# A change to a kernel

A Trainium2 kernel in raw Bass. Each change is traced through the code before it is run; then its result is given, and at the end why.

## The inputs

From the reference program:

~~~python
D_MODEL = 1024
BATCH = 1
SEQ = 256
DEPTH = 2
D_MIX = D_MODEL
HEAD_DIM = 64
A_HEADS = 4
A_WIDTH = A_HEADS * HEAD_DIM
A_CHUNK = 128
B_HEADS = 8
B_DK = 64
B_DV = 64
B_WIDTH = B_HEADS * B_DV
B_CONV = 4
B_CHUNK = 64
C_HEADS = 4
C_DK = 32
C_DV = 64
C_KEY = C_HEADS * C_DK
C_WIDTH = C_HEADS * C_DV
C_RANK = 16
C_TAU = 16.0
C_CHUNK = 64
D_FF = 2816
ALPHA = (2.0 * DEPTH) ** 0.25
BETA_INIT = (8.0 * DEPTH) ** -0.25
EPS = 1e-5
SPLITS = (A_WIDTH, A_WIDTH,
          3 * B_WIDTH, B_WIDTH, B_HEADS, B_HEADS,
          C_KEY, C_KEY, C_WIDTH, C_WIDTH, C_RANK)
D_IN = sum(SPLITS)
DEPTH_2 = 1
MIX_WIDTH = D_MODEL
A_WIDTH_2 = MIX_WIDTH // 2
B_WIDTH_2 = MIX_WIDTH - A_WIDTH_2
A_HEADS_2 = A_WIDTH_2 // HEAD_DIM
B_HEADS_2 = B_WIDTH_2 // (2 * HEAD_DIM)
DIL_PATTERNS = ((128, 1), (512, 4), (2048, 16))
BAND_BLOCK = 128
Q_BLOCK = 128
N_EXPERTS = 32
TOP_K = 4
D_FF_2 = D_MODEL
SWIGLU_LIMIT = 7.0
SWIGLU_ALPHA = 1.702
MOE_BLOCK = 128
RMS_EPS = 1e-6
def setup_inputs(seed=0):
    out = dict(first_inputs(seed))
    for name, value in second_inputs(seed + 1).items():
        if name != "x":
            out[name + "_2"] = value
    return out
def setup_inputs(seed=0):
    import zlib
    import numpy as np
    out = dict(_drawn_inputs(seed))
    spreads = {}
    factors = {'sgu_ln_g': 5.6,
     'sgu_ln_b': 8.0,
     'gla_gate_up': 2.705,
     'gla_gate_b': 5.015,
     'gla_norm_g': 2.787,
     'norm1_g_2': 3.433,
     'a_q_norm_g_2': 8.0,
     'a_k_norm_g_2': 8.0,
     'b_q_norm_g_2': 6.852,
     'b_k_norm_g_2': 6.672,
     'lambda_q1_2': 62.232,
     'lambda_k1_2': 200.0,
     'lambda_q2_2': 3.185,
     'diff_norm_g_2': 4.298,
     'b_router_2': 17.279,
     'b_gate_up_2': 38.856,
     'b_down_2': 48.944,
     'norm2_g_2': 2.814}
    for name, (base, spread) in spreads.items():
        noise = np.random.default_rng([zlib.crc32(name.encode()), seed]).standard_normal(out[name].shape)
        drawn = base * np.exp(spread * noise) if base else spread * noise
        out[name] = jnp.asarray(drawn.astype(out[name].dtype))
    for name, factor in factors.items():
        out[name] = (out[name] * factor).astype(out[name].dtype)
    return out
~~~

## The kernel

This version passes the check below. Parts that the changes do not touch are left out, as marked.

~~~python
import math
from contextlib import ExitStack
import concourse.bass as bass
from concourse import mybir
F32 = mybir.dt.float32
ALU = mybir.AluOpType
ACT = mybir.ActivationFunctionType
# ... lines 8 to 14 stand in the diff
PASSES = ((0, 0), (0, 1), (1, 0))
NEVER = -1e30
def ds1(i):
    return bass.ds(i, 1)
class Words:
    def __init__(self, memory, start, end):
        self.memory, self.at, self.end = memory, start, end
    def take(self, n):
        a = self.at
        self.at += n
        assert self.at <= self.end, (self.at, self.end)
        return self.memory[:, a:a + n]
    def rest(self):
        return Words(self.memory, self.at, self.end)
class Chain:
    def __init__(self, engine, sem):
        self.engine, self.sem, self.n = engine, sem, 0
# ... lines 32 to 49 left out
class Chip:
    def __init__(self, nc, D, T):
        self.nc, self.D, self.T = nc, D, T
        self.KD, self.NT = D // P, T // P
        self.words = 53120
        words = 1900 + (2 * self.NT + 2) * D + self.KD * T + RING * SLOT
        at = -(-nc.sbuf_base // 32) * 32
        self.memory = nc.alloc_sbuf_tensor("memory", [P, words], F32)
        self.rounded = nc.alloc_sbuf_tensor_at("memory_rounded", [P, words], F32R, offset=at)
        self.psum = nc.alloc_psum_tensor("banks", [P, 8, 512], F32)
# ... lines 60 to 64 left out
        self.later = w.take(P)
# ... lines 66 to 79 left out
        self.xT = w.take(self.KD * T).rearrange("p (k t) -> p k t", k=self.KD)
# ... lines 81 to 83 left out
        self.tmp = w.take(self.NT * D).rearrange("p (t d) -> p t d", t=self.NT)
# ... lines 85 to 90 left out
        self.once = semaphores(nc, "once", EXTRA)
    def slot(self, n):
        return n % RING
    def arrived(self, pe, n):
        pe.wait_ge(self.full[self.slot(n)], 16 * (n // RING + 1))
    def issue(self, sp, loads, lo, hi):
        for n in range(lo, min(hi, len(loads))):
            if n >= RING:
                sp.wait_ge(self.used, n - RING + 1)
            src = loads[n]
            dst = self.ring[:, self.slot(n), 0:src.shape[1] * src.shape[2]]
            sp.dma_start(dst.rearrange("p (a b) -> p a b", a=src.shape[1]), src)\
              .then_inc(self.full[self.slot(n)], 16)
def fill(chip, bank, n):
    for _ in range(n):
# ... lines 106 to 143 left out
    for tt in range(chip.NT):
# ... lines 145 to 149 left out
def post_norm(chip, s, gamma_beta, y_done, skip, eps, free_bank, between):
    nc, D = chip.nc, chip.D
    H = D // 2
    x, tmp, st, gbT = chip.x, chip.tmp, chip.stats, chip.gbT
# ... lines 154 to 176 left out
        def last_blocks(tt, lo=4, hi=8):
# ... lines 178 to 199 left out
        for tt in range(2):
# ... lines 201 to 238 left out
def ffn_phase(chip, s, spent, l, loads, base, F, FT, gamma_beta, skip, room, b_ada, rows_before, mod_before, on_gpsimd=None, columns=()):
    nc, D, KD, NT = chip.nc, chip.D, chip.KD, chip.NT
    STEPS, C = F // FT, FT // P
    gate, hidden = (chip.tmp[:, i, :].rearrange("p (t n) -> p t n", t=NT)[:, :, 0:FT] for i in range(2))
# ... lines 243 to 248 left out
    psum = chip.psum
# ... lines 250 to 262 left out
    first = range(2, 5)
# ... lines 264 to 276 left out
    with nc.Block() as block:
# ... lines 278 to 294 left out
        def _(pe):
            def gate_up_plain(tt):
                for q in range(2):
# ... lines 298 to 300 left out
                    rows = chip.ring[:, chip.slot(n), :].rearrange("p (k n) -> p k n", k=KD)
# ... lines 302 to 305 left out
            def gate_up(ft, tt):
# ... lines 307 to 310 left out
                for k in range(KD):
                    for xp, wp in PASSES:
                        rows = pairs[:, ft % 2, wp, :, :].rearrange("p q (k n) -> p q k n", k=KD)[:, :, k, :]
# ... lines 314 to 317 left out
            def turn(ft):
                pe.wait_ge(s["hidden"], NT * ft + NT)
                if ft >= 2:
                    pe.wait_ge(s["hidden_low"], ft - 1)
                for tt in range(NT):
                    for c in range(C):
                        j = tt * C + c
                        m = nc.tensor.transpose(psum[:, TURN + ft % 2, j * P:j * P + P],
                                                hidden[:, tt, c * P:c * P + P], chip.ident)
                m.then_inc(s["turned"], 1)
            def product(ft, tt, c, hp, wp, h):
                rows = down_rows[:, ft % 2, wp, :].rearrange("p (c n) -> p c n", c=C)
# ... lines 330 to 337 left out
            def down(ft):
                pe.wait_ge(s["hidden_low"], ft + 1)
                pe.wait_ge(chip.used, base + load_y(ft) + 1)
                last = ft == STEPS - 1
# ... lines 342 to 378 left out
        def _(act):
# ... lines 380 to 391 left out
            for ft in range(STEPS):
                silu(ft, 1)
                tiles = of_step(ft)
# ... lines 395 to 410 left out
        def _(dve):
# ... lines 412 to 425 left out
            def product(ft, tt):
# ... lines 427 to 438 left out
            for ft in range(STEPS):
                product(ft, 1)
                tiles = of_step(ft)
# ... lines 442 to 460 left out
def masks(chip, pool, chain):
    nc = chip.nc
    keep_where = nc.gpsimd.affine_select
    for m in (chip.chunk, chip.chunk_ones, chip.later):
        last = nc.gpsimd.memset(m, 1.0)
    chain(last)
    for m, cols in ((chip.chunk.rearrange("p (c n) -> p c n", c=2), 64), (chip.chunk_ones, P)):
        chain(keep_where(out=m, in_=m, compare_op=ALU.is_ge, fill=0.0, base=0,
                         pattern=[[-64, 2], [0, cols]], channel_multiplier=1))
        chain(keep_where(out=m, in_=m, compare_op=ALU.is_ge, fill=0.0, base=63,
                         pattern=[[64, 2], [0, cols]], channel_multiplier=-1))
    chain(nc.gpsimd.tensor_copy(chip.chunk_col, chip.chunk[:, 0:P:64]))
    chain(keep_where(out=chip.incl, in_=chip.chunk, compare_op=ALU.is_ge, fill=0.0, base=0,
                     pattern=[[1, P]], channel_multiplier=-1))
    chain(keep_where(out=chip.later, in_=chip.chunk, compare_op=ALU.is_gt, fill=0.0, base=0,
                     pattern=[[-1, P]], channel_multiplier=1))
# ... lines 477 to 491 left out
        chain(keep_where(out=m, in_=m, compare_op=ALU.is_ge, fill=0.0, base=0,
                         pattern=[[-2 * half, P // (2 * half)], [0, half]], channel_multiplier=1))
        chain(keep_where(out=m, in_=m, compare_op=ALU.is_ge, fill=0.0, base=half - 1,
                         pattern=[[2 * half, P // (2 * half)], [0, half]], channel_multiplier=-1))
# ... lines 496 to 498 left out
    chain(keep_where(out=m, in_=m, compare_op=ALU.is_ge, fill=0.0, base=0,
                     pattern=[[-32, 4], [0, 64]], channel_multiplier=1))
    chain(keep_where(out=m, in_=m, compare_op=ALU.is_ge, fill=0.0, base=31,
                     pattern=[[32, 4], [0, 64]], channel_multiplier=-1))
def constants(chip, s, x_in, c_in, loads):
    nc, NT = chip.nc, chip.NT
    c_rows = chip.norm_gb[0:8, 0, 0:P]
    with nc.Block() as block:
# ... lines 507 to 535 left out
        def block_of(tt, j):
            return (chip.xT[:, 4 * j:4 * j + 4, tt * P:tt * P + P],
                    chip.psum[:, 2 * tt + j, :].rearrange("p (k n) -> p k n", k=4))
# ... lines 539 to 554 left out
A_W, B_W, C_K, C_V = 256, 512, 128, 256
QKV0, Z0, M0, D_IN = 512, 2048, 2560, 3360
MT = (D_IN - M0) // 2
WIN_TILES = [("tokens", M0, MT), ("tokens", M0 + MT, MT),
# ... lines 559 to 562 left out
H_A, H_Z, H_M = 0, 512, 1024
H_COL = {M0: H_M, M0 + MT: H_M + MT, 0: H_A, Z0: H_Z}
BETA, DECAY, CQ, CK, CV, CR, CG = (H_M + v for v in (0, 8, 16, 144, 272, 528, 784))
# ... lines 566 to 576 left out
    for _, c0, n in WIN_TILES:
# ... lines 578 to 581 left out
def mix_phase(chip, s, spent, l, loads, base, par, gamma_beta, skip, room, rows_before, mod_before):
    nc, D, KD, NT = chip.nc, chip.D, chip.KD, chip.NT
    psum, ident = chip.psum, chip.ident
# ... lines 585 to 620 left out
    S = w.take(512).rearrange("p (b g v) -> p b g v", b=2, g=4)
# ... lines 622 to 627 left out
    rows, parT = w.take(P), w.take(52)
    bpar, gnorm = take3(2, 8), take3(2, 64)
    gate_up, gate_b, glowT = w.take(P), w.take(P), take3(NT, P)
    sp, spa, lg = take3(NT, 136), take3(NT, 136), take3(NT, 136)
# ... lines 632 to 646 left out
    with nc.Block() as block:
# ... lines 648 to 691 left out
        def _(pe):
# ... lines 693 to 746 left out
            def cumulate():
                pe.wait_ge(s["lg"], 1)
                for tt in range(NT):
                    bank = psum[:, 7 - tt, :]
# ... lines 751 to 985 left out
        def _(act):
            copy, func = nc.scalar.copy, nc.scalar.activation
            def evac(n):
                t, half = divmod(n, 2)
                kind, c0, cols = WIN_TILES[t]
# ... lines 991 to 1112 left out
        def _(dve):
# ... lines 1114 to 1173 left out
            def squares(tt):
# ... lines 1175 to 1177 left out
            def gated(tt):
# ... lines 1179 to 1182 left out
                gate = h[:, tt, H_Z:H_Z + 512].rearrange("p (g o v) -> p o g v", g=4, o=2)
                tt_op(gate, gate, split_heads(ob[:, tt, :, :]), ALU.mult).then_inc(s["b_out"], 1)
            def spatial_norm():
                dve.wait_ge(s["sgu_dev"], 1)
                for tt in range(NT):
                    v, st = h[:, tt, A_W:2 * A_W], sgst[:, tt, :]
# ... lines 1189 to 1273 left out
            for tt in range(NT):
# ... lines 1275 to 1277 left out
                gate = h[:, tt, CR:CR + 256].rearrange("p (h v) -> p h v", h=4)
# ... lines 1279 to 1350 left out
NE, TOP = 32, 4
# ... lines 1352 to 1368 left out
        self.acc = w.take(chip.NT * chip.D).rearrange("p (t d) -> p t d", t=chip.NT)
WIDE = 3 * P
N_OUT = 4
UNITS = 24
STEPS = 4
ALL = 2 * STEPS
def gate_up_pair(w_gate_up, e, j):
    return w_gate_up[0:1, ds1(e), 2 * j * P:2 * j * P + 2 * P, :].rearrange("a e (p c) n -> (a e p) (c n)", p=P)
def gate_up_rows(w_gate_up, e, k):
    j, c = divmod(k, 2)
    return gate_up_pair(w_gate_up, e, j)[:, c * SLOT:c * SLOT + SLOT]
def down_quad(w_down, e, j):
    return w_down[0:1, ds1(e), 4 * j * P:4 * j * P + 4 * P, :].rearrange("a e (p c) n -> (a e p) (c n)", p=P)
# ... lines 1382 to 1390 stand in the diff
def attend_loads(chip, w_in, w_out):
    project = [w_in[0:1, half * 4 * P:(half + 1) * 4 * P, t * 512:(t + 1) * 512]
               .rearrange("a (k p) n -> p (a k) n", p=P) for t in range(6) for half in range(2)]
    output = [w_out[0:1, 2 * P * i:2 * P * i + 2 * P, :].rearrange("a (k p) n -> p (a k) n", p=P)
              for i in range(N_OUT)]
    return project, output
SPLIT_WORDS = 4 * SLOT
PARTS_WORDS = SPLIT_WORDS + 2 * SLOT
class AttendRoom:
    def __init__(self, chip, parts, later, words, routed):
# ... lines 1401 to 1403 left out
        self.gate1 = self.b_down = chip.norm_gb[:, 0, :]
        w = Words(words, 0, words.shape[1])
        take3 = lambda a, b: w.take(a * b).rearrange("p (a b) -> p a b", a=a)
        self.proj = take3(chip.NT, 3072)
        self.gatesT = w.take(chip.T)
        at = w.at
# ... lines 1410 to 1415 left out
        last = words[:, at + 2 * SLOT:at + 3 * SLOT]
# ... lines 1417 to 1422 left out
        self.st, self.hst = w.take(32), w.take(192)
        self.wr = take3(8, NE)
        self.br, self.cst = w.take(NE), w.take(NE)
        self.ones, self.before = w.take(P), w.take(P)
        self.gains = w.take(4)
# ... lines 1428 to 1435 stand in the diff
PIECES = ((0, P), (P, WIDE))
def attend_phase(chip, s, spent, routed, room, par, loads, base, n_project, b_down, mod_row, w_gate_up, b_gate_up, w_down, rows_before):
    nc, D, KD, NT = chip.nc, chip.D, chip.KD, chip.NT
    psum, ident = chip.psum, chip.ident
    (norm1, a_q, a_k, b_q, b_k, lq1, lk1, lq2, lk2, diff_g, norm2, w_router, b_router) = par
    proj, st, hst, lam4 = room.proj, room.st, room.hst, room.lam4
# ... lines 1442 to 1447 left out
    squares = chip.tmp.rearrange("p t (k n) -> p (t k) n", k=4)
    halves = [slice(64 * c, 64 * c + 64) for c in range(2)]
# ... lines 1450 to 1455 left out
    o_ss = lambda i: hst[:, 168 + 2 * i:170 + 2 * i]
# ... lines 1457 to 1460 left out
    o_rows = lambda n: proj[:, :, 1536 * (n // STEPS) + P * (n % STEPS):][:, :, 0:P]
    with nc.Block() as block:
        @block.sync
        def _(sp):
# ... lines 1465 to 1480 left out
            for dst, src in small:
                sp.dma_start(dst, src).then_inc(s["small"], 16)
            for dst, src in thin:
                sp.dma_start(dst, src, allow_slow_non_contiguous=True).then_inc(s["small"], 16)
            chip.issue(sp, loads, base + RING, base + RING + 4)
            sp.wait_ge(s["x_final"], NT)
            sp.dma_start(room.gate1, mod_row[0:1, 2 * D:3 * D].to_broadcast([P, D])).then_inc(s["gate1"], 16)
            for r in range(0, P, NE):
                sp.dma_start(bias_raw[r:r + NE, :].rearrange("e (g n) -> e g n", g=2),
                             b_gate_up[0:1, :, :].rearrange("a e (g h n) -> (a e) h g n", g=2, h=2)[:, (r // NE) % 2, :, :])\
# ... lines 1491 to 1515 stand in the diff
            sel = nc.gpsimd.affine_select
            pool.sem_clear(spent)
            nc.gpsimd.iota(room.distance[:, 0:P], pattern=[[-1, P]], base=0, channel_multiplier=1)
# ... lines 1519 to 1547 left out
        def _(pe):
# ... lines 1549 to 1559 left out
            def unit(u):
# ... lines 1561 to 1564 left out
                first = True
                for j in range(2):
# ... lines 1567 to 1569 left out
                    for tt in range(NT):
                        for xp, wp in PASSES:
                            rows = split[:, u % 4, wp, :].rearrange("p (k n) -> p k n", k=2)
# ... lines 1573 to 1576 left out
                            first = False
                m.then_inc(s["split_used"], 1)
            def turn_heads(n):
# ... lines 1580 to 1582 left out
                bank = (4, 6, 0, 2)[n]
# ... lines 1584 to 1587 left out
            def score(n):
# ... lines 1589 to 1594 left out
                if n == 5:
                    pe.wait_ge(s["mixT"], 1)
# ... lines 1597 to 1602 left out
            def turn_w(n):
                if n < STEPS:
                    pe.wait_ge(s["exp"], n + 1)
                else:
                    pe.wait_ge(s["w"], n - STEPS + 1)
# ... lines 1608 to 1611 left out
            def pv(n):
# ... lines 1613 to 1622 left out
                m.then_inc(s["pv"], 1)
            def turn_a():
                pe.wait_ge(s["o"], STEPS)
# ... lines 1626 to 1628 left out
                m.then_inc(s["mix_turned"], 1)
            def turn_b(i):
                pe.wait_ge(s["d_out"], i + 1)
                pe.wait_ge(s["scored"], STEPS + 3 + i % 2)
                if i >= 2:
                    pe.wait_ge(s["mixT"], i)
                for tt in range(NT):
                    m = nc.tensor.transpose(psum[:, pair(STEPS + i) + 1, tt * P:tt * P + P], o_rows(STEPS + i)[:, tt, :], ident)
                m.then_inc(s["mix_turned"], 1)
            def output(k, tts=(0, 1), parts=(0, 1)):
                n = OUT + k // 2
                if tts[0] == 0 or parts == (0,):
                    chip.arrived(pe, n)
                    pe.wait_ge(s["mixT"], 1 if k < STEPS else k - STEPS + 2)
# ... lines 1643 to 1716 left out
            def turn_x(tt, h):
                pe.wait_ge(s["x_new"], 1 if tt == 0 else 2 + h)
# ... lines 1719 to 1737 left out
            logits(1, 1).then_inc(s["r_mm"], 1)
# ... lines 1739 to 1751 left out
        def _(act):
# ... lines 1753 to 1760 left out
            def x_lead(k):
                act.wait_ge(s["ht"], k + 1)
                func(x_parts[:, 0, k, :], chip.xT[:, k, :], ACT.Identity, bias=shift1T[:, k:k + 1]).then_inc(s["x_lead"], 1)
            def evac(t):
                act.wait_ge(s["split_used"], 4 * t + 4)
                bank = 2 * (t % 2)
                copy(proj[:, :, 512 * t:512 * t + 512], psum[:, bank:bank + 2, :]).then_inc(s["evac"], 1)
            def square_heads(n):
                act.wait_ge(s["evac"], (1, 2, 4, 5)[n])
                if n >= 2:
                    act.wait_ge(s["h_ss"], n - 1)
                func(head_squares(n), heads(n), ACT.Square).then_inc(s["sq_heads"], 1)
            def rms_heads(n):
                act.wait_ge(s["h_ss"], n + 1)
                func(head_rms(n), head_ss(n), ACT.Sqrt, bias=chip.eps[:, 2:3], scale=1 / HD).then_inc(s["h_rms"], 1)
            def take_keys(kind):
                act.wait_ge(s["heads_turned"], 2 * kind + 2)
                bank = (6, 2)[kind]
                copy(kT[kind].rearrange("p g (t n) -> p t g n", t=NT),
                     psum[:, bank:bank + 2, :].rearrange("p t (g n) -> p t g n", g=4)).then_inc(s["k_T"], 1)
            def exps(n):
                act.wait_ge(s["t_max"], n + 1)
                for c in range(2):
                    for tt, (a, b) in enumerate(PIECES):
                        i = 2 * c + tt
                        part = t_buf[:, n % 2, c, a:b]
                        m = func(part, part, ACT.Exp, scale=ATT_SCALE, bias=peak(n)[:, i:i + 1],
                                 accum_out=sums(n)[:, i:i + 1])
                m.then_inc(s["exp"], 1)
            def take_w(n):
                act.wait_ge(s["w_turned"], n + 1)
                if n >= 2:
                    act.wait_ge(s["pv"], n - 1)
                src = psum[:, pair(n):pair(n) + (2 if n < STEPS else 1), 0:WIDE]
                copy(wT[:, n % 2, 0:src.shape[1], :], src).then_inc(s["wT"], 1)
            def take_a():
                act.wait_ge(s["mix_turned"], 1)
                copy(chip.xT[:, 0:4, :].rearrange("p k (t n) -> p t k n", t=NT),
                     psum[:, 4:6, :].rearrange("p t (k n) -> p t k n", k=4)).then_inc(s["mixT"], 1)
            def take_b(i):
                act.wait_ge(s["mix_turned"], i + 2)
                copy(chip.xT[:, STEPS + i, :], psum[:, pair(STEPS + i) + 1, 0:chip.T]).then_inc(s["mixT"], 1)
# ... lines 1803 to 1809 stand in the diff
                func(o_rms(i), o_ss(i), ACT.Sqrt, bias=chip.eps[:, 2:3], scale=1 / P).then_inc(s["d_rms"], 1)
            func(squares[:, 0:4, :], chip.xT[:, 0:4, :], ACT.Square).then_inc(s["sq_act"], 1)
            lead(0)
            lead(1)
# ... lines 1814 to 1836 left out
            func(st[:, 20:22], st[:, 22:24], ACT.Exp).then_inc(s["lam_e"], 1)
# ... lines 1838 to 1865 left out
            copy(chip.bias_table[halves[0], :], bias_raw[halves[0], :]).then_inc(s["bias_lead"], 1)
            act.wait_ge(s["bias_lead"], 1)
            copy(chip.bias_low[halves[1], :], bias_raw[halves[1], :]).then_inc(s["bias_lead"], 1)
# ... lines 1869 to 1891 left out
            def first_blocks(tt):
                act.wait_ge(s["x_turned"], 2 * tt + 1)
                for k in range(4):
                    m = func(chip.xT[:, k, tt * P:tt * P + P], psum[:, 4 + 2 * tt, k * P:k * P + P], ACT.Identity,
                             scale=gain2T[:, k:k + 1])
# ... lines 1897 to 1903 stand in the diff
            square(1)
            act.wait_ge(s["n_ss"], 2)
            func(st[:, 2:4], st[:, 0:2], ACT.Sqrt, bias=chip.eps[:, 2:3], scale=1 / D).then_inc(s["n_rms"], 1)
            act.wait_ge(s["rank"], 1)
            for tt in range(NT):
                m = func(routed.gates[:, tt, :], room.logit[:, tt, 0:NE], ACT.Exp, bias=st[:, 10 + tt:11 + tt])
# ... lines 1910 to 1913 left out
        def _(dve):
# ... lines 1915 to 1940 left out
            def small_ones():
                dve.wait_ge(s["small"], 16 * SMALL)
                chain(tt_op(lam4[:, 0:4:2, :], lam4[:, 0:4:2, :], lam4[:, 1:4:2, :], ALU.mult))
                red(st[:, 22:24], lam4[:, 0:4:2, :], AX, ALU.add).then_inc(s["lam"], 1)
# ... lines 1945 to 1962 left out
            def sum_heads(n):
                dve.wait_ge(s["sq_heads"], n + 1)
                red(head_ss(n).rearrange("p (t h) -> p t h", t=NT),
                    head_squares(n).rearrange("p t (h d) -> p t h d", d=HD), AX, ALU.add).then_inc(s["h_ss"], 1)
# ... lines 1967 to 1974 left out
            def take_queries(kind):
                dve.wait_ge(s["heads_turned"], 2 * kind + 1)
                bank = (4, 0)[kind]
# ... lines 1978 to 2009 left out
            def take_o(n):
                dve.wait_ge(s["pv"], n + 1)
                if n < STEPS:
                    chain(recip(sums(n), sums(n)))
                    for tt in range(NT):
                        src = psum[:, pair(n), 0:2 * P].rearrange("p (c t d) -> p c t d", c=2, t=NT)[:, :, tt, :]
# ... lines 2016 to 2028 left out
            tt_op(squares[:, 4:8, :], chip.xT[:, 4:8, :], chip.xT[:, 4:8, :], ALU.mult).then_inc(s["sq_dve"], 1)
# ... lines 2030 to 2117 left out
            norm_o(3)
            dve.wait_ge(s["bias_lead"], 2)
            tt_op(chip.bias_table[halves[1], :], bias_raw[halves[1], :], chip.bias_low[halves[1], :].bitcast(F32), ALU.subtract)
            dve.wait_ge(s["gate1"], 16)
# ... lines 2122 to 2129 stand in the diff
            def last_blocks(tt):
                dve.wait_ge(s["x_turned"], 2 * tt + 2)
                for k in range(4, 8):
                    m = ts(chip.xT[:, k, tt * P:tt * P + P], psum[:, 5 + 2 * tt, (k - 4) * P:(k - 3) * P],
# ... lines 2134 to 2141 left out
            dve.wait_ge(s["r_mm"], 1)
# ... lines 2143 to 2164 left out
CAP = 64
ACC, GATE_BANK, UP_BANK, Y_BANK, SHARED_BANK = 0, 4, 5, 6, 7
EXPERTS = ("gates tables_turned gatesT down_rows xe_low chain picked gu_read g_ready sig gated hidden sel back back_turned back_out gathered rows_out rows_turned xe "
           "turned act ye scat last_half down_bias tables scat_first first_rows last_rows")
def reach(eng, sem, value):
    if not isinstance(value, int) or value > 0:
        eng.wait_ge(sem, value)
def first_experts_loads(w_gate_up):
    return [gate_up_rows(w_gate_up, 0, k).unsqueeze(1) for k in range(RING)]
D_EXPERT = 1024
HALF = D_EXPERT // 2
EXPERT_WORDS = 2 * CAP + 256 + 256 + 3 * HALF + 2 * 8 * CAP + HALF + 3
LATE_WORDS = 2048 + 256 + 256 + 1 + 4 * 1024 + 256 + NE + 1 + 6 * SLOT + 2 * P
class ExpertRoom:
    def __init__(self, chip, words, attend):
        self.double, self.more, self.once = attend.double, attend.more, attend.once
        w = Words(words, 0, EXPERT_WORDS)
        take3 = lambda a, b: w.take(a * b).rearrange("p (a b) -> p a b", a=a)
        self.bias = chip.bias_table.rearrange("p (g n) -> p g n", g=2)
        self.pick, self.halves, self.rows = chip.bias_pick, chip.bias_halves, chip.bias_rows
        self.sel = take3(chip.NT, CAP)
        self.back = take3(chip.NT, P)
        self.scatterT = take3(chip.NT, P)
        self.gate, self.up, self.sig = (w.take(HALF) for _ in range(3))
        self.xeT, self.actT = take3(8, CAP), take3(8, CAP)
        self.ye = self.xe = w.take(HALF)
class LateRoom:
    def __init__(self, chip, words):
        w = Words(words, 0, words.shape[1])
        self.bias_row, self.bias = w.take(2048), chip.norm_gb.rearrange("p s d -> p (s d)")
        self.sel = w.take(256).rearrange("p (t n) -> p t n", t=2)
        self.idle = w.take(1)
        self.sig = w.take(1024)
        self.gate, self.up, self.ye = (w.take(1024) for _ in range(3))
        self.selT = w.take(256).rearrange("p (t n) -> p t n", t=2)
        self.rows_of_e = w.take(256).rearrange("p (t n) -> p t n", t=2)
        self.places = w.take(2 * P).rearrange("p (a n) -> p a n", a=2)
        self.xeT, self.actT = chip.xT[:, :, 0:P], chip.xT[:, :, P:2 * P]
        rest = w.take(6 * SLOT).rearrange("p (s n) -> p s n", s=6)
        self.rows = [chip.ring[:, i, :] for i in range(6)] + [rest[:, i, :] for i in range(6)]
# ... lines 2205 to 2211 stand in the diff
def experts_phase(chip, s, spent, base, routed, room, gatesT, b_down_rows, b_down, w_gate_up, b_gate_up, w_down, out):
    nc, D, KD, NT = chip.nc, chip.D, chip.KD, chip.NT
    psum, ident = chip.psum, chip.ident
    G8, D4 = KD, KD // 2
    LAST = NE - 1
    first_turn = lambda e: isinstance(e, int) and e == 0
    outside = lambda e: isinstance(e, int) and e == -1
    CYCLE = 2 * RING
    assert LOADS == CYCLE and CYCLE - G8 == D4
    def number(e, j):
# ... lines 2222 to 2235 stand in the diff
    def slot(e, j):
        i = once(e, j)
        if i is not None:
            return room.once[i]
        p = in_cycle(e, j)[0]
        return chip.ring[:, chip.slot(base + p), :] if p < RING else room.more[p - RING]
    def full(e, j):
        i = once(e, j)
        if i is not None:
            return chip.once[i]
        p = in_cycle(e, j)[0]
        return chip.full[chip.slot(base + p)] if p < RING else chip.more[p - RING]
    def filled(e, j):
        if once(e, j) is not None:
            return 16
        p, turn, beyond = in_cycle(e, j)
# ... lines 2252 to 2258 stand in the diff
        p = in_cycle(e, j)[0]
        if p >= RING:
            return room.double[(p - RING) // 2]
        i = chip.slot(base + p)
        return chip.ring[:, i:i + 2, :].rearrange("p s n -> p (s n)")
# ... lines 2264 to 2270 stand in the diff
        return full(e, j - j % 2), filled(e, j - j % 2)
# ... lines 2272 to 2281 stand in the diff
        return room.xeT if isinstance(e, int) and e == LAST else room.actT
    halves = [slice(CAP * h, CAP * h + CAP) for h in range(2)]
    with nc.Block() as block:
        @block.sync
        def _(sp):
            down_rows = lambda e, k: down_pair(w_down, e, k)
            def load(e, j, src):
                if not isinstance(e, int) or number(e, j) >= CYCLE:
                    sp.wait_ge(chip.used, emptied(e, j))
                sp.dma_start(slot(e, j), src).then_inc(full(e, j), 16)
            def load_both(e, j, src):
                sp.wait_ge(chip.used, emptied(e, j + 1))
                sp.dma_start(both(e, j), src).then_inc(full(e, j), 16)
            def turn(e):
                if isinstance(e, int) and e == LAST:
                    for k in range(G8):
                        load(LAST, k, gate_up_rows(w_gate_up, LAST, k))
                    for k in range(D4):
                        load(LAST, G8 + k, down_rows(LAST - 1, k))
                    return
# ... lines 2302 to 2325 stand in the diff
                load(NE, k, down_rows(LAST, k))
            sp.wait_ge(chip.used, emptied(NE, D4 - 1))
            for c, sem in enumerate((full(NE, D4 - 1), s["last_half"])):
                part = slice(c * D_EXPERT, c * D_EXPERT + D_EXPERT)
                sp.dma_start(slot(NE, D4 - 1)[:, part], down_rows(LAST, D4 - 1)[:, part]).then_inc(sem, 16)
# ... lines 2331 to 2338 left out
        def _(pe):
            mm = nc.tensor.matmul
            def gate_up(e, tiles, between=None, later=None):
                pe.wait_ge(s["xe"], e + 1)
# ... lines 2343 to 2350 left out
                for k in tiles:
                    pe.wait_ge(*landed(e, k))
                    rows = slot(e, k)
# ... lines 2354 to 2361 left out
                    if k == 5 and later:
                        later()
            def down(e, j0, tiles=range(D4), bank=Y_BANK):
                if tiles[0] == 0:
                    pe.wait_ge(s["act"], e)
# ... lines 2367 to 2380 stand in the diff
                return isinstance(e, int) and e == NE and i == D4 - 1
            def turn_back(e):
                pe.wait_ge(s["back"], e)
                pe.wait_ge(s["act"], e)
# ... lines 2385 to 2394 left out
            def turn_rows(e):
# ... lines 2396 to 2399 left out
                for c in range(4):
                    bank = Y_BANK if outside(e) and c >= 2 else SHARED_BANK
# ... lines 2402 to 2414 left out
            def turn_hidden(e):
                pe.wait_ge(s["hidden"], e + 1)
                if isinstance(e, int) and e == LAST:
                    pe.wait_ge(s["back_out"], LAST)
                else:
                    pe.wait_ge(s["xe"], e + 2)
# ... lines 2421 to 2424 left out
            def scatter(e):
                pe.wait_ge(s["ye"], e)
# ... lines 2427 to 2441 left out
            def turn(e):
                gate_up(e, range(AHEAD if isinstance(e, int) and e == 1 else 0, G8), lambda: middle(e))
                turn_rows(e)
                down(e, G8)
                turn_hidden(e)
                scatter(e)
# ... lines 2448 to 2451 left out
            gate_up(0, range(G8), lambda: middle(0), lambda: turn_rows(0))
            add_x(chip, 1, 1)
            fill(chip, Y_BANK, 1)
# ... lines 2455 to 2470 stand in the diff
            turn_hidden(LAST)
            down(LAST, G8, (2, 3))
            down(NE, 0, (0,), GATE_BANK)
            scatter(LAST)
# ... lines 2475 to 2478 left out
        def _(act):
# ... lines 2480 to 2491 left out
            def take_gathered(e):
# ... lines 2493 to 2498 left out
                m.then_inc(s["xe"], 1)
            def sigmoid(e):
                act.wait_ge(s["g_ready"], e + 1)
                nc.scalar.activation(room.sig, room.gate, ACT.Sigmoid, scale=1.702).then_inc(s["sig"], 1)
# ... lines 2503 to 2523 left out
            copy(routed.acc[:, 0, 0:512], psum[:, 0, :]).then_inc(s["first_rows"], 1)
            act.wait_ge(s["scat"], NE)
            copy(routed.acc[:, 1, 0:512], psum[:, 2, :]).then_inc(s["last_rows"], 1)
        @block.vector
        def _(dve):
# ... lines 2529 to 2543 left out
            def weights_of_tokens():
                chain = Chain(dve, s["chain"])
                st = chip.stats
# ... lines 2547 to 2549 left out
                tt_op(routed.gates, routed.gates, each_col(st[:, 40:42], NE), ALU.mult).then_inc(s["gates"], 1)
# ... lines 2551 to 2560 left out
            def pick(e):
                ts(room.pick, room.halves, room.rows[:, ds1(e)], None, ALU.mult).then_inc(s["picked"], 1)
            def activate(e):
                dve.wait_ge(chip.used, taken(e, G8))
                reach(dve, s["turned"], e)
                ts(room.gate, psum[:, GATE_BANK, :], 7.0, None, ALU.min).then_inc(s["g_ready"], 1)
                ts(room.up, psum[:, UP_BANK, :], 7.0, -7.0, ALU.min, ALU.max).then_inc(s["gu_read"], 1)
# ... lines 2568 to 2570 left out
                dve.wait_ge(s["sig"], e + 1)
                tt_op(room.gate, room.gate, room.sig, ALU.mult).then_inc(s["gated"], 1)
# ... lines 2573 to 2576 left out
            def take_down(e, done, bank=Y_BANK):
                dve.wait_ge(chip.used, done)
                reach(dve, s["scat"], e - 1)
                tt_op(room.ye, psum[:, bank, :], gate2, ALU.mult).then_inc(s["ye"], 1)
# ... lines 2581 to 2611 left out
def late_round(chip, s, routed, room, w_gate_up, b_gate_up, w_down, e, half, gate2_row, out):
    nc, D, KD, NT = chip.nc, chip.D, chip.KD, chip.NT
    psum, ident, rows = chip.psum, chip.ident, room.rows
    flat = lambda b, n: psum[:, b:b + n, :].rearrange("p b n -> p (b n)")
    columns = lambda x, k: x.rearrange("p (j n c) -> p j c n", j=KD // 2, c=2)[:, k // 2, k % 2, :]
    with nc.Block() as block:
# ... lines 2618 to 2695 left out
        def _(dve):
# ... lines 2697 to 2719 left out
            for tt in range(NT):
                acc = routed.acc[:, tt, :]
# ... lines 2722 to 2738 left out
def second_half(chip, s_attend, s_first, s_late, routed, par, loads, base, n_project, mod_row, w_gate_up, b_gate_up, w_down, b_down, out, rows_before):
    nc = chip.nc
    with nc.sbuf_tensor("attend_words", [P, ATTEND_WORDS], F32) as words:
        with nc.sbuf_tensor("attend_parts", [P, PARTS_WORDS], F32R) as parts:
            pass
        with nc.sbuf_tensor("attend_later", [P, PARTS_WORDS], F32) as later:
# ... lines 2745 to 2748 left out
    with nc.sbuf_tensor("late_room", [P, LATE_WORDS], F32) as words:
        late_experts(chip, s_late, routed, LateRoom(chip, words), w_gate_up, b_gate_up, w_down, mod_row[0:1, 5 * chip.D:6 * chip.D], out)
FFN_STEP = 256
WIDE_SET, SLIM_SET = 100, 30
# ... lines 2753 to 2757 left out
def build(nc, a, out):
    DEPTH, D, F = a["ffn1_w1"].shape
    T = a["x"].shape[1]
    alpha = (2.0 * DEPTH) ** 0.25
    chip = Chip(nc, D, T)
    wide, slim = semaphores(nc, "wide", WIDE_SET), semaphores(nc, "slim", SLIM_SET)
# ... lines 2764 to 2768 left out
    loads, base = [], []
# ... lines 2770 to 2779 left out
    for l in range(DEPTH):
        def ffn(i, on_gpsimd=None, columns=()):
# ... lines 2782 to 2786 left out
            with nc.sbuf_tensor(f"ffn_room_{l}_{i}", [P, chip.words - chip.fixed], F32R) as room:
# ... lines 2788 to 2792 left out
        with nc.sbuf_tensor(f"mix_room_{l}", [P, chip.words - chip.fixed], F32) as room:
# ... lines 2794 to 2820 left out
~~~

## The check

Each version is built for the chip and then run in the instruction-level simulator with its race detector on. The run must end, and the outputs must be finite and agree with the reference within bounds. A version can fail by a data race, a semaphore race, a deadlock, NaN or inf, wrong values, a read of memory that it has not written, or a refusal by the build. The simulator fills memory that was never written with NaN and refuses most reads of bytes that still belong to an earlier tile.

## Change 1, to the kernel above

~~~diff
--- before.py
+++ after.py
@@ -8,7 +8,8 @@
 AX = mybir.AxisListType.X
 P = 128
 RING = 6
-EXTRA, APART = 8, 18
+GROUPS = ((8, 4), (13, 2), (18, 4))
+EXTRA = sum(n for _, n in GROUPS)
 SLOT = 2048
 F32R = mybir.dt.float32r
 MOD_BANK = 7
@@ -1382,9 +1383,13 @@
 def down_pair(w_down, e, k):
     j, c = divmod(k, 2)
     return down_quad(w_down, e, j)[:, c * SLOT:c * SLOT + SLOT]
-FREE_EARLY = 7
-def once_rows(w_gate_up, w_down, i):
-    return down_pair(w_down, APART - 1, i) if i < 4 else gate_up_rows(w_gate_up, APART + 1, i - 4)
+FREE_EARLY = 9
+def load_once(chip, sp, room, w_down, i):
+    e, k = [(e, k) for e, n in GROUPS for k in range(n)][i]
+    dst, src = room.once[i], down_pair(w_down, e - 1, k).rearrange("p (c n) -> p c n", c=2)
+    if len(dst.shape) == 4:
+        src = src.rearrange("p c (h n) -> p c h n", h=2)
+    sp.dma_start(dst, src).then_inc(chip.once[i], 16)
 def add_x(chip, tt, h):
     chip.nc.tensor.matmul(chip.psum[:, ACC + 2 * tt + h, :], chip.ident, chip.x[:, tt, h * 512:h * 512 + 512], start=True, stop=True,
                           skip_group_check=True)
@@ -1428,8 +1433,13 @@
         self.mod2T = take3(3, chip.KD)
         self.logit, self.marked = take3(chip.NT, NE + TOP), take3(chip.NT, NE + TOP)
         acc = routed.acc.rearrange("p t d -> p (t d)")
-        self.once = [later[:, 0:SLOT], later[:, SLOT:2 * SLOT], last, acc, words[:, 2 * SLOT:3 * SLOT],
-                     *(v.rearrange("p a b -> p (a b)") for v in (chip.tmp, chip.xT)), words[:, at + 3 * SLOT:at + 4 * SLOT]]
+        in_two = lambda v: v.rearrange("p (c n) -> p c n", c=2)
+        self.product = self.proj[:, :, 2048:3072]
+        first_kind = self.proj[:, :, 512:1536]
+        o_columns = self.proj.rearrange("p t (k n) -> p t k n", k=2)[:, :, :, 0:512]
+        self.once = [in_two(later[:, 0:SLOT]), in_two(later[:, SLOT:2 * SLOT]), first_kind, chip.tmp, in_two(last), in_two(acc),
+                     o_columns, self.product, in_two(chip.xT.rearrange("p k t -> p (k t)")),
+                     in_two(words[:, at + 3 * SLOT:at + 4 * SLOT])]
         self.t_buf = acc[:, 0:4 * WIDE].rearrange("p (b c n) -> p b c n", b=2, c=2)
         self.rows_rms = acc[:, 4 * WIDE:4 * WIDE + chip.T]
 ATTEND_WORDS = 6144 + 256 + SLOT + 3 * WIDE + 4 * WIDE + 2048 + 4 * HD + P + 32 + 192 + 8 * NE + 2 * NE + 2 * P + 4 + 24 + 10 * NE - 2 * NE + 4 * TOP
@@ -1491,25 +1501,29 @@
                     .then_inc(s["bias"], 16)
             chip.issue(sp, loads, base + RING + 4, OUT + RING)
             sp.wait_ge(s["split_used"], UNITS)
-            once = lambda i: sp.dma_start(room.once[i], once_rows(w_gate_up, w_down, i)).then_inc(chip.once[i], 16)
+            once = lambda i: load_once(chip, sp, room, w_down, i)
             for m in range(RING, 2 * RING - 1):
                 dst = room.more[m - RING]
                 sp.dma_start(dst, gate_up_rows(w_gate_up, *divmod(m, KD))).then_inc(chip.more[m - RING], 16)
             once(0)
             once(1)
+            sp.wait_ge(s["pv"], STEPS)
+            once(2)
+            sp.wait_ge(s["h_ss"], 4)
+            once(3)
             chip.issue(sp, loads, OUT + RING, OUT + RING + 2)
             sp.wait_ge(s["pv"], ALL)
             sp.dma_start(room.more[RING - 1], gate_up_rows(w_gate_up, *divmod(2 * RING - 1, KD))).then_inc(chip.more[RING - 1], 16)
-            once(2)
-            once(3)
+            once(4)
+            once(5)
             chip.issue(sp, loads, OUT + RING + 2, OUT + RING + 3)
-            sp.wait_ge(s["mixT"], 1 + STEPS)
-            once(4)
+            sp.wait_ge(s["mix_turned"], 1 + STEPS)
+            once(6)
             chip.issue(sp, loads, OUT + RING + 3, OUT + RING + N_OUT)
             sp.wait_ge(s["n_ss"], NT)
-            once(5)
+            once(7)
             sp.wait_ge(s["r_mm"], 1)
-            once(6)
+            once(8)
         @block.gpsimd
         def _(pool):
             chain = Chain(pool, s["pchain"])
@@ -1803,7 +1817,7 @@
             def o_squares(i):
                 act.wait_ge(s["o"], STEPS + i + 1)
                 for tt in range(NT):
-                    m = func(squares[:, tt, 0:P], o_rows(STEPS + i)[:, tt, :], ACT.Square, accum_out=o_ss(i)[:, tt:tt + 1])
+                    m = func(room.product[:, tt, 0:P], o_rows(STEPS + i)[:, tt, :], ACT.Square, accum_out=o_ss(i)[:, tt:tt + 1])
                 m.then_inc(s["d_ss"], 1)
             def o_deviation(i):
                 act.wait_ge(s["d_ss"], i + 1)
@@ -1897,7 +1911,7 @@
                 m.then_inc(s["hT_first"], 1)
             def square(tt):
                 act.wait_ge(s["x_new"], 1 + 2 * tt)
-                func(chip.tmp[:, tt, :], chip.x[:, tt, :], ACT.Square, accum_out=st[:, tt:tt + 1]).then_inc(s["n_ss"], 1)
+                func(room.product[:, tt, :], chip.x[:, tt, :], ACT.Square, accum_out=st[:, tt:tt + 1]).then_inc(s["n_ss"], 1)
             square(0)
             first_blocks(0)
             first_blocks(1)
@@ -2122,8 +2136,8 @@
             def new_x(tt, cols, *mixed):
                 dve.wait_ge(*mixed)
                 both = psum[:, 2 * tt:2 * tt + 2, :].rearrange("p b n -> p (b n)")
-                chain(tt_op(chip.tmp[:, tt, cols], room.gate1[:, cols], both[:, cols], ALU.mult))
-                tt_op(chip.x[:, tt, cols], chip.x[:, tt, cols], chip.tmp[:, tt, cols], ALU.add).then_inc(s["x_new"], 1)
+                chain(tt_op(room.product[:, tt, cols], room.gate1[:, cols], both[:, cols], ALU.mult))
+                tt_op(chip.x[:, tt, cols], chip.x[:, tt, cols], room.product[:, tt, cols], ALU.add).then_inc(s["x_new"], 1)
             new_x(0, slice(0, D), s["mixed"], 1)
             new_x(1, slice(0, D // 2), s["mixed"], 2)
             new_x(1, slice(D // 2, D), chip.used, OUT + N_OUT)
@@ -2205,7 +2219,7 @@
 def store(chip, sp, routed, out, tt, done):
     sp.dma_start(out[0:1, tt * P:tt * P + P, :].rearrange("b p d -> (b p) d"), routed.acc[:, tt, :]).then_inc(done, 16)
 AHEAD = 2
-QUIET = 12
+QUIET = 23
 class Passed:
     def __init__(self):
         self.tiles = 0
@@ -2222,14 +2236,19 @@
         return j if first_turn(e) else G8 + LOADS * (e - 1) + j
     def taken(e, j):
         return base + j if first_turn(e) else e * LOADS + (base + j - D4)
-    apart = number(APART, G8)
+    groups = [(number(e, G8), tiles) for e, tiles in GROUPS]
     passed = Passed()
+    def passed_at(n):
+        return sum(tiles for start, tiles in groups if n >= start + tiles)
     def once(e, j):
-        return number(e, j) - apart if isinstance(e, int) and apart <= number(e, j) < apart + EXTRA else None
+        for start, tiles in groups:
+            if isinstance(e, int) and start <= number(e, j) < start + tiles:
+                return passed_at(start) + number(e, j) - start
+        return None
     def in_cycle(e, j):
         if isinstance(e, int):
             n = number(e, j)
-            turn, p = divmod(n if n < apart else n - EXTRA, CYCLE)
+            turn, p = divmod(n - passed_at(n), CYCLE)
             return p, 0, turn
         beyond, p = divmod(G8 + j - passed.tiles, CYCLE)
         return p, e, beyond - 1
@@ -2252,7 +2271,7 @@
         first = 16 * ((base + p) // RING + 1) if p < RING else 16
         return first + 16 * beyond if isinstance(e, int) else turn * 16 + (first + 16 * beyond)
     def alone(e, j):
-        return once(e, j) is not None or isinstance(e, int) and (number(e, j) < CYCLE or last_tiles(e, j))
+        return once(e, j) is not None or isinstance(e, int) and (number(e, j) < CYCLE + D4 or last_tiles(e, j))
     def last_tiles(e, j):
         return isinstance(e, int) and number(e, j) >= number(LAST, 0)
     def both(e, j):
@@ -2264,7 +2283,7 @@
     def landed(e, j):
         if last_tiles(e, j) and j % 2:
             p = in_cycle(e, j)[0]
-            alone_so_far = 3 if e == NE else 2
+            alone_so_far = (3 if e == NE else 2) + (p < D4)
             return full(e, j), 16 * ((base + p) // RING + alone_so_far) if p < RING else 16 * alone_so_far
         if alone(e, j):
             return full(e, j), filled(e, j)
@@ -2272,10 +2291,18 @@
     def emptied(e, j):
         if not isinstance(e, int):
             return taken(e, j - CYCLE + 1)
-        n = number(e, j) - CYCLE
-        if n + CYCLE >= apart:
-            n -= EXTRA
-        return base + (n if n < apart else n + EXTRA) + 1
+        n = number(e, j)
+        n -= passed_at(n) + CYCLE
+        for start, tiles in groups:
+            if n >= start:
+                n += tiles
+        return base + n + 1
+    def block_of(tile, c, h):
+        if len(tile.shape) == 4:
+            return tile[:, c, h, :]
+        if len(tile.shape) == 3:
+            return tile[:, c, h * HALF:h * HALF + HALF]
+        return tile[:, c * D_EXPERT + h * HALF:c * D_EXPERT + h * HALF + HALF]
     def rows_in(e):
         return room.actT if first_turn(e) else room.xeT
     def act_rows(e):
@@ -2302,24 +2329,29 @@
                 if not isinstance(e, int):
                     j0 = 0
                 else:
-                    j0 = D4 // 2 if e == 1 else (EXTRA - D4) // 2 if e == APART + 1 else 0
+                    j0 = D4 // 2 if e == 1 else 0
                 for j in range(j0, G8 // 2):
-                    load_both(e, 2 * j, gate_up_pair(w_gate_up, e, j))
-                if isinstance(e, int) and e == APART:
-                    return
-                load_both(e, G8, down_quad(w_down, e - 1, 0))
-                load_both(e, G8 + 2, down_quad(w_down, e - 1, 1))
+                    if isinstance(e, int) and e == 1:
+                        load(e, 2 * j, gate_up_rows(w_gate_up, e, 2 * j))
+                        load(e, 2 * j + 1, gate_up_rows(w_gate_up, e, 2 * j + 1))
+                    else:
+                        load_both(e, 2 * j, gate_up_pair(w_gate_up, e, j))
+                for j in range(2):
+                    if once(e, G8 + 2 * j) is None:
+                        load_both(e, G8 + 2 * j, down_quad(w_down, e - 1, j))
             sp.dma_start(b_down_rows[0:NE, :], b_down[0:1, :, :].rearrange("a e n -> (a e) n")).then_inc(s["down_rows"], 16)
             for i in range(FREE_EARLY, EXTRA):
-                sp.dma_start(room.once[i], once_rows(w_gate_up, w_down, i)).then_inc(chip.once[i], 16)
+                load_once(chip, sp, room, w_down, i)
             turn(1)
-            passed.tiles = 0
-            with sp.Fori(2, APART) as e:
-                turn(e)
-            for e in range(APART, APART + 3):
-                turn(e)
-            passed.tiles = EXTRA
-            with sp.Fori(APART + 3, LAST) as e:
+            passed.tiles, first = 0, 2
+            for group, tiles in GROUPS:
+                with sp.Fori(first, group) as e:
+                    turn(e)
+                turn(group)
+                turn(group + 1)
+                passed.tiles += tiles
+                first = group + 2
+            with sp.Fori(first, LAST) as e:
                 turn(e)
             turn(LAST)
             for k in range(D4 - 1):
@@ -2367,14 +2399,13 @@
                     reach(pe, s["ye"], e - 1 if bank == Y_BANK else 0)
                 for i in tiles:
                     pe.wait_ge(*landed(e, j0 + i))
-                    rows = slot(e, j0 + i)
+                    tile = slot(e, j0 + i)
                     for c in range(2):
                         k = 2 * i + c
                         if in_halves(e, i) and c == 1:
                             pe.wait_ge(s["last_half"], 16)
                         for h in range(2):
-                            m = mm(psum[halves[h], bank, :], act_rows(e - 1)[:, k, :],
-                                   rows[:, c * D_EXPERT + h * HALF:c * D_EXPERT + h * HALF + HALF],
+                            m = mm(psum[halves[h], bank, :], act_rows(e - 1)[:, k, :], block_of(tile, c, h),
                                    start=(k == 0), stop=(k == KD - 1))
                     m.then_inc(chip.used, 1)
             def in_halves(e, i):
@@ -2455,16 +2486,17 @@
             gate_up(1, range(AHEAD))
             turn_hidden(0)
             turn(1)
-            passed.tiles = 0
-            with pe.Fori(2, QUIET) as e:
+            passed.tiles, first = 0, 2
+            for group, tiles in GROUPS:
+                with pe.Fori(first, group) as e:
+                    turn(e)
+                turn(group)
+                passed.tiles += tiles
+                first = group + 1
+            with pe.Fori(first, QUIET) as e:
                 turn(e)
             add_bias()
-            with pe.Fori(QUIET, APART) as e:
-                turn(e)
-            for e in range(APART, APART + 2):
-                turn(e)
-            passed.tiles = EXTRA
-            with pe.Fori(APART + 2, LAST) as e:
+            with pe.Fori(QUIET, LAST) as e:
                 turn(e)
             gate_up(LAST, range(G8), lambda: turn_back(LAST))
             down(LAST, G8, (0, 1))
~~~

### Trace

1. Hunks in order.
 - Constants: `GROUPS = ((8, 4), (13, 2), (18, 4))`, `EXTRA` becomes 10; `APART` goes.
 - `load_once` replaces `once_rows`; `FREE_EARLY` goes from 7 to 9.
 - `room.once` gets ten buffers; new names are `room.product`, `first_kind` and `o_columns`.
 - Attend sync queue: new places and waits for once(2) to once(8).
 - `o_squares`, `square` and `new_x` move scratch from `chip.tmp`/`squares` to `room.product`.
 - `QUIET` goes from 12 to 23.
 - Experts phase: `once`, `in_cycle`, `alone`, `landed`, `emptied`, `block_of`, and the loops of the load and tensor queues.

2. Numbering. CYCLE = 12, G8 = 8, D4 = 4, and LOADS == CYCLE. number(e,j) = 8 + 12(e-1) + j, so number(e,8) = 12e + 4. Group starts are 100 (4 tiles), 160 (2) and 220 (4). passed_at gives 0 below 104, 4 from 104, 6 from 162 and 10 from 224. Inside a group `once` answers first. once(8,8..11) gives 0..3; once(13,8..9) gives 4..5; once(18,8..11) gives 6..9. `load_once` enumerates the same order and loads `down_pair(w_down, e - 1, k)`, the weights used at (e, G8+k). Indices and contents match.

3. Is the cycle position right in the symbolic loops? There `in_cycle(e,j)` uses `divmod(G8 + j - passed.tiles, 12)` and turn = e + beyond - 1.
 - Passed 0, e=2, j=0: n = 20, giving p 8, turn 1. Symbolic: divmod(8,12) = (0,8), beyond -1, turn e-1 = 1. Equal.
 - Passed 4, e=10: n = 116, less 4 is 112, divmod gives (9,4). Symbolic: 8-4 = 4, beyond -1, turn 9. Equal.
 - Passed 6, e=15: n = 176-6 = 170, giving (14,2). Symbolic: p 2, turn 14. Equal.
 - Passed 10, e=20: n = 236-10 = 226, giving (18,10). Symbolic: 8-10 = -2, divmod (-1,10), beyond -2 inside the return, turn 18. Equal.

4. Load-queue loops. Fori(2,8), 8, 9; passed 4; Fori(10,13), 13, 14; passed 6; Fori(15,18), 18, 19; passed 10; Fori(20,31). Tensor loops: Fori(2,8), 8; passed 4; Fori(9,13), 13; passed 6; Fori(14,18), 18; passed 10; Fori(19,23); `add_bias`; Fori(23,31). `LAST` = 31. Every expert occurs once on each.

5. `emptied` symbolic returns `taken(e, j-11)` = 12e + base + j - 15; number = 12e - 4 + j, so this is base + number - 12 + 1. It assumes that the preceding 12 tiles hold no once tile. With passed 4, the first symbolic load is e=10, j=0, n=112, waiting for tile 100, a once tile. True predecessor: cycle index 112-4 = 108, less 12 is 96, tile 96. Expert 9 is unrolled. Which e=10 loads are wrong? Cycle index 108 corresponds to position 0 of turn 9; previous user is index 96, tile 96. Waiting for tile 100 to be used is later than needed. Later is safe for data; can it deadlock? Load 112 waits for consumption of tile 100+1, which comes from once memory and needs earlier loads only up to 100. No cycle. In order on the load queue, loads to 111 precede.

6. Integer `emptied`, e=9, j=0: n = 104, passed 4, n = 88, no group reached: base+89. Cycle index 100, predecessor 88. Correct. e=14, j=0: n = 164, less 6 and 12 = 146, at or above 100 so 150; below 160. Cycle index 158, predecessor 146, number 150. Correct. e=19, j=0: n=224-10-12 = 202; +4 = 206; +2 = 208; below 220. Predecessor index 202 is number 208. Correct. Group iteration with n exactly at start: n=100 goes to 104, right.

7. Pairs. `load_both(e, 2j)` needs p even and the ring slots adjacent. All passed values are even, so p parity is kept. For p < RING the pair is `chip.slot(base+p)` and the next; base's parity was already required. p = 5/6 never splits a pair since pairs start even. Position p and group sizes keep pairs within one turn.

8. Semaphore counts are the delicate piece: `load_both` increments only `full(e, j)`, the even tile's semaphore, and `landed` for a pair returns `full(e, j - j % 2), filled(e, j - j % 2)`. So odd semaphores are bumped only by single loads. Before, `alone` was number < 12 and last_tiles; turn 0 loaded singly. Now `alone` covers number < 16, and expert 1's tiles j=4..7 (numbers 12..15) are singles through `load`. In turn(1), j0 = 2, so j = 2, 3 load tiles 4, 5, 6, 7: numbers 12 to 15, positions 0 to 3. Consistent with `CYCLE + D4` = 16. Then (1,8..11), numbers 16..19, go as pairs, once is None. Good.

9. Odd counts after that. Positions 1 and 3 get one increment for turn 0, one for turn 1, then pairs (none), then the last singles. `landed` for last odd tiles: alone_so_far = 2 (+1 for p < 4), or 3 for NE. number(31,0) = 368, less 10 = 358, divmod 12 = (29,10). Thus tiles j=0,1 are at p 10, 11; j=2..11 at p 0..9; NE j=0,1 at p 10, 11 and j=2,3 at p 0, 1. Odd singles: p=11 (31,1): second single, 2, right. p=1 (31,3): third, 2+1 = 3, right. p=3 (31,5): 3, right. p=5, 7, 9: 2, right. NE,1 at p 11: third, 3, right. NE,3 at p=1: fourth, 3+1 = 4, right. The sync queue loads the first half into `full(NE, 3)`, one increment. For p < RING the form `16 * ((base+p)//RING + n)` continues the earlier ring use. Even semaphores get one increment each turn either way, and `filled` uses turn.

10. Do even semaphores with integer e agree? `filled` integer branch is `turn * 16`-like from the printed return; symbolic and integer turns were shown equal in step 3. The wait at (1, 5), p=1, alone, turn 1: first+16, two singles on that odd semaphore. Right.

11. Single loads in turn(1): `load` waits `emptied(1, j)`: n = 12 - 12 = 0, base+1; number >= CYCLE holds. For the odd one, n=13 gives base+2. Fine. Tensor reads with AHEAD = 2 touch only tiles 0, 1 early.

12. Shapes. `down_pair` is [128, 2048]; viewed (c n) with c=2, n=1024. `block_of` 3-D: `tile[:, c, h*512:...]`; 4-D: `tile[:, c, h, :]` for `o_columns`, which is proj "p t (k n)" with k=2, n=1536, first 512: columns 0..511 and 1536..2047. The source is split h=2, n=512. Consistent. `in_two(acc)`: acc is already flattened to [P,2048]; fine. `in_two(last)` and the words slices are 2048 wide. NT = 2, so chip.tmp is [P,2,1024]. DMA dtypes: once buffers are F32, as before; the matmul operands formerly were F32 too.

13. Lifetimes of once buffers. proj occupies [P,2,3072]: columns 512..1535 (`first_kind`), 0..511 and 1536..2047 (`o_columns`), 2048..3071 (`product`).
 - `first_kind` is written after `pv` >= 4. Proj columns are evacuated as t=0..5: t0 0..511, t1 512..1023, t2 1024..1535, t3.. the second kind. So t0/t1/t2 are q, k, v of kind 0. `o_rows(n<4)` uses 128n in 0..511; second kind uses 1536..2047. After pv(3), values of kind 0 (t2) are finished; keys (t1) were transposed earlier. `square_heads` indices evac (1,2,4,5) read t0, t1, t3, t4. head_squares(1) reads heads(1) = t1, on ACT, before scoring of kind 0. Good: normalised keys precede pv.
 - once(3), chip.tmp after `h_ss` >= 4: `squares` is a tmp view, head_squares its likely slice, last read by the fourth h_ss. `o_squares` is now moved to `product`, `new_x` and `square` too. Any other tmp use after that is in left-out lines.

14. Does `product` get written while live? It covers t4 and t5 of kind 1 (2048..2559 keys, 2560..3071 values). `o_squares(i)` writes `room.product[:, tt, 0:P]`, columns 2048..2175, after o(4+i). The key rows were read by the transposes before scores; pv of later units reads values at 2560 and up. For i=0 the write follows o >= 5, hence pv(4), hence score(4), hence kind-1 `turn_heads`, complete by then: all keys turned in `heads_turned` 4. ACT itself waited `heads_turned` in `take_keys`. Safe. `new_x` writes the full product after `mixed`, which follows all pv. But is there write-after-write between ACT `o_squares` and DVE `new_x`? DVE reaches it through d_rms/norm_o(3), which needs d_ss. Ordered.

15. `square(tt)` writes `product[:, tt, :]` after `x_new` >= 1+2tt; the new_x add that reads `product[:, tt]` increments x_new. tt=0: 1; tt=1: 3. Ordered. once(7) into `product` waits `n_ss` >= NT = 2: both squares finished. The DVE reads came before. Good.

16. once(6), `o_columns`, waits `mix_turned` >= 5: turn_a gives 1, turn_b(0..3) give 2..5. turn_b transposes read `o_rows(4..7)`, columns 1536..2047; turn_a read 0..511. The norm writes precede turns. ACT `o_squares` reads are done before d_out. Previously mixT >= 5 protected acc; now acc, once(5), waits only pv >= 8.

17. Once(5) to acc: previously once(3) was acc at the same place after `pv` ALL; same buffer. acc holds `t_buf` and `rows_rms`. Old index 2 was `last`, 3 acc; new 4 `last`, 5 acc. Same waits. Old index 4, words[2*SLOT:3*SLOT] (inside proj), is dropped. Old 5 tmp at n_ss, old 6 xT at r_mm; new 8 xT at r_mm. Old 7 / new 9 loads in the experts phase.

18. Are the once buffers live in the experts phase until their reading? chip.tmp: experts' use of tmp formerly was reserved until expert 19; now tile 3, at expert 8. acc is consumed at expert 13, earlier than at expert 18, so `routed.acc` being output at the end is fine. But ExpertRoom's words occupy EXPERT_WORDS = 128+256+256+1536+1024+512+3 = 3715; placed where in memory? Its words argument is in left-out lines. proj is 6144 words at the start of attend words. The old once[4] was words[4096:6144], live in the experts phase, so ExpertRoom, if at the start of the same words, spans 0..3714, clear of 4096. The new `first_kind` is row tt=0 columns 512..1535 and row tt=1 words 3584..4607; `o_columns` includes words 0..511; these would overlap it. `product` words are 2048..3071 and 5120..6143. So where does ExpertRoom sit?

19. The call is unprinted (2745 to 2748). ExpertRoom takes `words` separately from `attend`, beside `later`/`parts`. The `parts` tensor is PARTS_WORDS = 12288 and `later` overlays its bytes; later[:, 0:4096] serves once 0, 1, and double/more occupy 12288 words in total too. `last` is words[at+2*SLOT...], and at+3*SLOT is once(9). at = 6144 + 256 = 6400, and AttendRoom's remaining region at at+0..2*SLOT is unclaimed by the once list: 6400..10495, 4096 words, enough for 3715. Old index 4 starting at 2*SLOT left 0..4095 of words free, also enough for 3715. Both are possible; `more`/`double` need 6 slots = 12288 words, and `later[:, 0:2*SLOT]` are once, leaving 4 slots there, so `more` may reach into other words. The deciding lines are left out.

20. That the old list stepped around words[0:4096] and around at..at+4096 means one holds ExpertRoom and the other `more` slots (4 in `later` remaining plus 2 = 6). `more[0..4]` are loaded once split_used reaches 24, when proj is still live with heads, so these five cannot lie in proj; `more[5]`, needing `pv` ALL, and `double` pairs it with `more[4]`, contiguous. So the two further slots lie outside proj: likely later's four plus two near `at`. Then words[0:4096] is the remaining place for ExpertRoom. At issue: once(9)'s wait until the experts phase and `last` at at+2*SLOT after pv ALL fit t/w buffers (3+4 WIDE = 2688 words: `wT`, etc.) behind the SLOT that `ATTEND_WORDS` counts first, live to pv ALL. `later` is SPLIT_WORDS (8192) plus 2 slots: split weights, free at split_used 24, yields 4 slots; x_parts the other 2. Six slots in `later`, of which two are once(0), (1): `more[0..3]` in the other four. `more[4]`, `more[5]` elsewhere stay undetermined.

21. Since the author's list keeps once(9) late and gives `FREE_EARLY` 9 all of proj, ExpertRoom could have been placed in unprinted chip memory as well. The printed lines do not show a collision. DMA order: once(6..8) loads may land in later blocks; the tensor engine waits `chip.once[i]` at 16 through `landed`. Good.

22. `QUIET` 23: `add_bias` at expert 23 needs once tiles no longer? It likely reads gatesT and down_rows, written under waits; moving it later keeps them met. gatesT sits in `room.gatesT` (words 6144..), outside proj. b_down_rows has its home in `self.b_down`, `chip.norm_gb[:, 0, :]`, not shared with a once tile; the `s["down_rows"]` load comes before once(9), at the phase start. QUIET was 12 with acc live to 18, so no tie to acc shows.

23. Semaphore count: `chip.once` has EXTRA = 10 rather than 8; two more. The total with wide 100, slim 30 and others cannot be formed but grows by two.

24. Deadlock on the sync queue: once(2) waits `pv` >= 4 before `chip.issue(OUT+RING, ...)`, loads of later output tiles. Does pv(3) need those? Output tiles 0.. follow pv; loads up to OUT+RING-1 were issued earlier. `h_ss` >= 4 is DVE on evac 5, reached without output loads. Then issue waits `used`, met by later work. No cycle. `more[5]` is unchanged.

25. Weighing: numbering, turns, single/pair counts, widened `alone`, and scratch moves all close. The riskiest access is the proj-resident once tiles against ExpertRoom's unseen placement; the write side is closed by `sp.wait_ge(s["mix_turned"], 1 + STEPS)` and `sp.wait_ge(s["n_ss"], NT)`. Forecast: it passes, with the unseen overlap as the residual risk, which would show as a race.

Verdict before the run: it passes the check (chance of passing: 68 in 100).

### Result

The version failed with a data race.

~~~text
RaceCondition: Single-core race (core 0)
WRITE(attend_words) without proper synchronization with prior op WRITE(attend_words) that updates once6 to 16, but this WRITE only waited on once6 >= 0. The prior op is SDMA packets on HWDGE queue of SP (qSPDynamicHW) engines 0,1,2,3,4,5,6,7,8,9,10,11,12,13,14,15 (#319 on engine 0).
Prior Instruction I-9857 :  SP DMACopy wait:S[wide45]>=5 out=[dt.float32@attend_words_set:[[14668, 128], [1536, 4], [1, 512]]] in=[dt.float32@in_w_down_2_set+17825792:[[4096, 128], [512, 4], [1, 512]]] queue=qSPDynamicHW mode=Copy oob_is_err=True cce_op=AluOpType.bypass single_packet=False ant_dge_precooked=True  update:S[once6]+=16
Current Instruction I-12775 : DVE TensorScalarPtr out=[dt.float32@attend_words_set:[[14668, 128], [1, 64]]] in=[dt.float32@kept_set+318:[[3522, 128], [1, 64]], dt.float32@kept_set+130:[[3522, 128], [1, 1]], dt.float32@kept_set+196:[[3522, 128], [1, 1]]] op0=AluOpType.is_equal reverse0=False op1=AluOpType.mult reverse1=False apply_transpose=False is_tensor_scalar_addr=False is_scalar_tensor_tensor=False is_tensor_tensor_scan=False negate_second_output=False 
~~~

## Trying a fix

Step 18 names the overlap that step 21 dismissed: once6's SP write, from attend_words word 0, meets DVE's 64-word write there, which only waited on once6 >= 0. once(2) and once(7) overlap too. ExpertRoom fills words 0 to 3714, so proj can lend only 4096 to 6143.

~~~diff
--- before.py
+++ after.py
@@ -9,5 +9,5 @@
 P = 128
 RING = 6
-GROUPS = ((8, 4), (13, 2), (18, 4))
+GROUPS = ((8, 4), (13, 2), (18, 2))
 EXTRA = sum(n for _, n in GROUPS)
 SLOT = 2048
@@ -1384,5 +1384,5 @@
     j, c = divmod(k, 2)
     return down_quad(w_down, e, j)[:, c * SLOT:c * SLOT + SLOT]
-FREE_EARLY = 9
+FREE_EARLY = 7
 def load_once(chip, sp, room, w_down, i):
     e, k = [(e, k) for e, n in GROUPS for k in range(n)][i]
@@ -1436,8 +1436,6 @@
         in_two = lambda v: v.rearrange("p (c n) -> p c n", c=2)
         self.product = self.proj[:, :, 2048:3072]
-        first_kind = self.proj[:, :, 512:1536]
-        o_columns = self.proj.rearrange("p t (k n) -> p t k n", k=2)[:, :, :, 0:512]
-        self.once = [in_two(later[:, 0:SLOT]), in_two(later[:, SLOT:2 * SLOT]), first_kind, chip.tmp, in_two(last), in_two(acc),
-                     o_columns, self.product, in_two(chip.xT.rearrange("p k t -> p (k t)")),
+        self.once = [in_two(later[:, 0:SLOT]), in_two(later[:, SLOT:2 * SLOT]), chip.tmp, in_two(last), in_two(acc),
+                     in_two(words[:, 2 * SLOT:3 * SLOT]), in_two(chip.xT.rearrange("p k t -> p (k t)")),
                      in_two(words[:, at + 3 * SLOT:at + 4 * SLOT])]
         self.t_buf = acc[:, 0:4 * WIDE].rearrange("p (b c n) -> p b c n", b=2, c=2)
@@ -1509,20 +1507,18 @@
             once(1)
             sp.wait_ge(s["pv"], STEPS)
+            sp.wait_ge(s["h_ss"], 4)
             once(2)
-            sp.wait_ge(s["h_ss"], 4)
-            once(3)
             chip.issue(sp, loads, OUT + RING, OUT + RING + 2)
             sp.wait_ge(s["pv"], ALL)
             sp.dma_start(room.more[RING - 1], gate_up_rows(w_gate_up, *divmod(2 * RING - 1, KD))).then_inc(chip.more[RING - 1], 16)
+            once(3)
             once(4)
-            once(5)
             chip.issue(sp, loads, OUT + RING + 2, OUT + RING + 3)
             sp.wait_ge(s["mix_turned"], 1 + STEPS)
-            once(6)
             chip.issue(sp, loads, OUT + RING + 3, OUT + RING + N_OUT)
             sp.wait_ge(s["n_ss"], NT)
-            once(7)
+            once(5)
             sp.wait_ge(s["r_mm"], 1)
-            once(8)
+            once(6)
         @block.gpsimd
         def _(pool):
~~~

Eight tiles remain, and none touches words 0 to 3714. The tile at 4096 to 6143 waits for mix_turned 5 and n_ss 2, after the last scratch use of product. EXTRA is 8, so number(31, 0) = 368 becomes index 360, position 0; the single-load counts come out as 3 at positions 1 and 3, 2 beyond, and 4 for NE. Expert 18 now mixes once tiles with one pair. Left-out uses of tmp or b_down_rows are the remaining risk. Chance of passing: 80 in 100.

The patched version passed the check.

The run confirms that the race is gone in simulation; the patched version was not run on a chip. The patch cures the fault: no once tile is left in the room. The three tiles in `proj` give way to one, so `EXTRA` is 8 again, as before the change, while the groups at experts 8, 13 and 18 stay. `sp.wait_ge(s["pv"], STEPS)` stays, though `first_kind`, the tile loaded right behind it, is gone; whether `chip.tmp` needs that wait rests on left-out lines. The cause's "fills words 0 to 3714" is slightly off: the printed buffers of `ExpertRoom` take 3712 words, and `EXPERT_WORDS` allows 3715. Its "can lend only 4096 to 6143" does not follow either, since the room does not reach words 3715 to 4095. The room's place rested on a left-out call; the message bears it out.

## Why change 1 failed

Nothing else may write a word of a tile loaded ahead between the start of its load and its last read, and the load must come after the last use of what the words held before. The rule follows from the layout; the Trainium skill's architecture page calls unsynchronised access to one memory a real hazard. Before the change, the once list skipped words 0 to 4095 of `attend_words`. A chip is harmed: expert buffers overwrite down weights of experts 7 and 17, which are read in turns 8 and 18, and a wait of the expert buffers' writes for the loads alone would not save them.

The trace in hindsight. Step 20 reached the cause, "words[0:4096] is the remaining place for ExpertRoom", and step 18 had laid out the overlaps that this gives. Step 21 then dropped this: "could have been placed in unprinted chip memory as well". Nothing in the print supports that. Before `late_room`, the printed lines of `second_half` open only `attend_words`, `attend_parts` and `attend_later`, and a room at offset 0 of `later` would already have collided with the earlier list's `later[:, 0:SLOT]`. Step 19's alternative, the region at 6400, would need the left-out call to pass a slice, since `Words(words, 0, EXPERT_WORDS)` starts at 0 of what it is given. Step 25 then called the overlap a residual risk.

Step 5 is also false: number(10, 0) is 116, not 112. `emptied(10, 0)` is base + 105, and the predecessor is tile 104 (116 - 4 - 12 = 100, plus 4), so it is exact, not late. Step 16's last sentence is false as well: the earlier once(4), behind `mixT` >= 5, filled `words[:, 2 * SLOT:3 * SLOT]`, and `acc` was once(3), behind `pv` >= 8, as step 17 says. Step 24 calls the loads from `OUT + RING` on output tiles, but `N_OUT` is 4, so they lie past the last of these; its finding of no cycle does not rest on that.

To carry over. When a change prefetches long-lived tiles into another phase's scratch, lay the later phase's room over the same tensor word by word. A gap that the earlier list of buffers left may mean that something already lives there.
